# A change to a kernel

A Trainium2 kernel in raw Bass. Each change is traced through the code before it is run; then its result is given, and at the end why.

## The inputs

From the reference program:

~~~python
D_MODEL = 1024
BATCH = 1
SEQ = 512
DEPTH = 1
DEC_BATCH = 8
DEC_SEQ = 16
PAST_LEN = 256
CHUNK = 64
Q_BLOCK = 128
ROPE_THETA = 10000.0
EPS = 1e-6
RET_HEADS = 4
RET_DK = D_MODEL // RET_HEADS
RET_DV = 2 * RET_DK
RET_W_QK = RET_HEADS * RET_DK
RET_W_V = RET_HEADS * RET_DV
DIFF_HEADS = 8
DIFF_DH = D_MODEL // (2 * DIFF_HEADS)
DIFF_DV = 2 * DIFF_DH
DIFF_W_QK = DIFF_HEADS * 2 * DIFF_DH
DIFF_W_V = DIFF_HEADS * DIFF_DV
N_BRANCHES = 2
IN_COLS = 2 * RET_W_QK + 2 * RET_W_V + 2 * DIFF_W_QK + DIFF_W_V + N_BRANCHES * D_MODEL
N_GROUPS = 4
EXPERTS_PER_GROUP = 4
N_EXPERTS = N_GROUPS * EXPERTS_PER_GROUP
TOP_K = 2
D_EXPERT = 512
kernel_name = 'hybrid_retention_diffattn_hmoe_stream_step'
~~~

The reference program's inputs, by name, type and shape:

~~~text
x_prompt: float32 [1, 512, 1024]
x_sample: float32 [8, 16, 1024]
c_prompt: float32 [1, 1024]
c_sample: float32 [8, 1024]
cache_diff_k: float32 [1, 8, 256, 8, 128]
cache_diff_v: float32 [1, 8, 256, 8, 128]
state_ret: float32 [1, 8, 4, 256, 512]
w_ada: float32 [1, 1024, 6144]
b_ada: float32 [1, 6144]
norm1_g: float32 [1, 1024]
w_in: float32 [1, 1024, 11264]
diff_qnorm_g: float32 [1, 64]
diff_knorm_g: float32 [1, 64]
diff_lambda_q1: float32 [1, 64]
diff_lambda_k1: float32 [1, 64]
diff_lambda_q2: float32 [1, 64]
diff_lambda_k2: float32 [1, 64]
diff_subln_g: float32 [1, 128]
w_br_ret: float32 [1, 2048, 1024]
w_br_diff: float32 [1, 1024, 1024]
w_out: float32 [1, 1024, 1024]
norm2_g: float32 [1, 1024]
w_group: float32 [1, 1024, 4]
b_group: float32 [1, 4]
w_expert_router: float32 [1, 1024, 16]
b_expert: float32 [1, 16]
w1: float32 [1, 16, 1024, 512]
w3: float32 [1, 16, 1024, 512]
w2: float32 [1, 16, 512, 1024]
~~~

## The kernel

This version passes the check below. Parts that the changes do not touch are left out, as marked.

~~~python
import math
from contextlib import ExitStack
from typing import NamedTuple
import numpy as np
import concourse.bass as bass
from concourse import mybir
F32 = mybir.dt.float32
F32R = mybir.dt.float32r
I32 = mybir.dt.int32
BF16 = mybir.dt.bfloat16
ALU = mybir.AluOpType
ACT = mybir.ActivationFunctionType
AX = mybir.AxisListType.X
P = 128
D_MODEL = 1024
SEQ = 512
DEC_B = 8
DEC_L = 16
PAST = 256
CHUNK = 64
EPS = 1e-6
NT = (SEQ + DEC_B * DEC_L) // P
NP_T = SEQ // P
KT = D_MODEL // P
RH, RDK, RDV = 4, 256, 512
DH, DDH, DDV = 8, 64, 128
LAM_INIT = 0.8 - 0.6 * math.exp(0.0)
N_EXP = 16
D_EXP = 512
CAP = P
# ... lines 31 to 33 left out
W = 512
NEG = -1e30
T_DEC, T_SMP, T_KDEC, T_KROW, T_QDEC = 0, 512, 640, 644, 646
# ... lines 37 to 39 left out
        self.nc, self.at, self.end = nc, start, end
    def __call__(self, name, shape, dt, at=None):
# ... lines 42 to 49 left out
    def __init__(self, eng, sem, base=0):
        self.eng, self.sem, self.base, self.n = eng, sem, base, 0
# ... lines 52 to 65 left out
def bc(ap, shape):
    return ap.broadcast_to(shape)
# ... lines 68 to 83 left out
    for _ in range(3):
# ... lines 85 to 96 left out
        before = [0] * NT
# ... lines 98 to 105 left out
def retention_order():
    pieces, banks, jobs = [], [], []
# ... lines 108 to 112 left out
    for h in range(RH + 1):
        first = f"QK{h}" if h < RH else "GR0"
# ... lines 115 to 127 left out
        ad, sp = unit()
# ... lines 129 to 138 left out
def phase_r(nc, io, K):
# ... lines 140 to 146 left out
    with ExitStack() as ctx:
        sem = lambda name: K.semaphore("r_" + name)
# ... lines 149 to 152 left out
        sb = Map(nc, K.phase_base, K.sbuf_end)
        K.acc_ret = sb("acc_ret", [P, NT, D_MODEL], F32)
        K.after_acc_ret = sb.at
# ... lines 156 to 158 left out
        gate = sb("r_gate", [P, NT, RDV], F32)
# ... lines 160 to 196 left out
        X = ctx.enter_context(nc.psum_tensor("r_X", [P, W], F32))
# ... lines 198 to 212 left out
        sumsq, var_done, std_done, oT_hi_done, gated, gr_done, fin = map(
            sem, ("sumsq", "var_done", "std_done", "oT_hi_done", "gated", "gate_ret_done", "acc_done"))
        block = ctx.enter_context(nc.Block())
        w_in, w_ada = io["w_in"][0], io["w_ada"][0]
# ... lines 217 to 254 left out
        def _(sp):
# ... lines 256 to 410 left out
        def _(pool):
# ... lines 412 to 418 left out
            for name in weights:
                h = int(name[-1])
                for p in range(4 if name != "DK0" else 3):
                    split_lo(name, p)
                    if name[0] == "G" and name[1] != "R" and p == 0:
# ... lines 424 to 434 left out
                        row, by = qk[:, NP_T, 1], tab[:, T_KROW:T_KROW + 1]
# ... lines 436 to 450 left out
        def _(act):
# ... lines 452 to 490 left out
            def squares(h, t):
                bank, base = (X, RH * 0) if t == NP_T else (pj[t], 0)
# ... lines 493 to 525 left out
            for h in range(RH + 1):
                first = f"QK{h}" if h < RH else "GR0"
# ... lines 528 to 593 left out
        def _(dve):
# ... lines 595 to 653 left out
                dve.tensor_copy(qkT[:, :, t * P:(t + 1) * P], job_bank("T", h, t)[:].rearrange("p (k c) -> p k c", c=P)) \
# ... lines 655 to 663 left out
                dve.scalar_tensor_tensor(S[:, u % 8], S[:, u % 8], K.g16[:, h:h + 1], job_bank("U", h, u)[:], ALU.mult, ALU.add) \
# ... lines 665 to 758 left out
        def _(pe):
# ... lines 760 to 840 left out
            def spread(u):
                job_taken(pe, "AD", u)
                out = small("SP", u)
                pe.matmul(out[0:9, 0:UW], sel[:, 0:9], mod[:, u % 2], start=True, stop=True).then_inc(sm_done, 1)
# ... lines 845 to 981 left out
            hT = (K.hT_hi, K.hT_lo)
# ... lines 983 to 1002 left out
DIFF_GROUPS = ("K0", "V0", "Q1", "K1", "V1", "GD0", "GD1", "BR0", "BR1")
# ... lines 1004 to 1013 left out
        self.first, self.period = ((84, 4), (194, 3))[i]
# ... lines 1015 to 1017 left out
        self.bank = (((0, 1, 2, 0, 1), (2, 0, 1, 2, 0)), ((1,) * NT, (0, 1, 2, 0, 1)))[i]
# ... lines 1019 to 1030 left out
    def stream(self, h, after, every=4, count=DEC_B):
# ... lines 1032 to 1050 left out
class Jobs:
    def __init__(self, halves):
        self.number, self.bank, self.turn = {}, {}, {}
# ... lines 1054 to 1057 left out
        for h in range(STEPS * len(DIFF_GROUPS)):
            for at in halves:
# ... lines 1060 to 1073 left out
                if some(at.turned(h)):
                    add(2, "A", i, at.turned(h))
# ... lines 1076 to 1078 left out
                    add(0, "K", i, at.keys_turned(h), 0)
                    add(1, "K", i, at.keys_turned(h), 1)
                if some(at.s_scored(h)):
# ... lines 1082 to 1087 stand in the diff
    def __init__(self, nc, io, K, ctx, banks):
        self.io, self.K = io, K
        sem = lambda name: K.semaphore("m_" + name)
        many = lambda name, n: [sem(f"{name}{i}") for i in range(n)]
        base, hT, wt = K.phase_base, K.hT_at, K.wts_at
        piece = lambda name, at, dt=F32: nc.alloc_sbuf_tensor_at("m_" + name, [P, 2, W], dt, offset=at)
        row = lambda name, at: nc.alloc_sbuf_tensor_at("m_" + name, [P, D_MODEL], F32, offset=at)
        at = [base + 49152 + 4096 * p for p in range(3)] + [base + 88064]
        self.raw0 = [piece(f"raw_first{p}", at[p]) for p in range(4)]
        self.lo0 = [piece(f"lo_first{p}", at[p], F32R) for p in range(4)]
        self.hi0 = [piece(f"hi_first{p}", base + 4096 * p, F32R) for p in range(4)]
# ... lines 1099 to 1110 stand in the diff
        last_aT = tuple(sb(f"m_aT_last_{n}", [P, 4, P], F32R) for n in ("hi", "lo"))
        sb = Map(nc, base + 32768, base + 40960)
        self.su = sb("m_su", [P, W], F32)
        self.aT_hi = sb("m_aT_hi", [P, 4, P], F32R)
        self.aT_lo = sb("m_aT_lo", [P, 4, P], F32R)
        self.aT = [(self.aT_hi, self.aT_lo)] * (N_EXP - 1)
# ... lines 1117 to 1122 stand in the diff
        self.wv = sb("m_wv", [P, 2, NT], F32)
# ... lines 1124 to 1129 stand in the diff
        self.tok_in = sb("m_tok_in", [P, NT, 2], F32)
        self.tok = nc.alloc_sbuf_tensor_at("m_tok", [P, NT, 2], BF16, offset=sb.at)
        assert sb.at + 32 <= K.sbuf_end
        self.oh = [nc.alloc_sbuf_tensor_at(f"m_oh{e}", [P, NT, P], BF16, offset=hi_at[6 + e // 3] + 1280 * (e % 3)) for e in range(N_EXP)]
        self.U, self.V, self.Y, self.T, self.AT, self.X = banks[0], banks[1], banks[2:4], banks[4:6], banks[6], banks[7]
# ... lines 1135 to 1137 left out
        self.oh_done, self.slots_done, self.slots_taken = map(sem, ("chosen", "slots_done", "slots_taken"))
        self.xe_zero, self.go, self.xe_in, self.consts, self.tok_done = sem("xe_zero"), sem("pool_goes_on"), many("xe_in", 2), sem("consts_in"), sem("tok_done")
        self.link = sem("dve_link")
        self.t_done, self.t_hi, self.t_lo, self.su_done, self.a_done, self.at_done, self.at_hi, self.at_lo = map(
# ... lines 1142 to 1147 stand in the diff
        return eng.value_load(self.K.rounds[0:1, 0:1], min_val=1, max_val=5)
    def source(self, n):
        if n < 4:
            w, e, p = "w1", 0, n
        else:
# ... lines 1153 to 1155 left out
            if n >= first_piece("W3", N_EXP - 1):
# ... lines 1157 to 1166 left out
    def piece_used(self, r, n):
        return self.used, r * PIECES + n + 1
# ... lines 1169 to 1172 left out
    def chosen(self, r, e):
        return self.oh_done, r * N_EXP + e + 1
# ... lines 1175 to 1185 stand in the diff
        for m in range(PIECES):
            yield m, (m - 4) // 12, (m - 4) % 12
# ... lines 1188 to 1190 left out
    def run_sp(self, sp):
        io = self.io
        R = self.rounds(sp)
        with sp.Fori(0, R) as r:
            for n in range(4, PIECES):
                e = (n - 28) // 12
                if n >= 28 and (n - 28) % 12 == 0:
                    self.send_y(sp, r, e)
                if n == 8:
# ... lines 1200 to 1208 stand in the diff
                sp.dma_start(out, self.K.x1[:, t]).then_inc(self.out, 16)
            sp.wait_ge(self.out, r * (NT * 16) + NT * 16)
            sp.sem_inc(self.stored, 1)
    def send_y(self, sp, r, e):
        sp.wait_ge(self.y_taken, r * (2 * N_EXP) + 2 * e + 2)
        sp.dma_start(self.io["yg"][e * P:(e + 1) * P], self.yst[e % 2][:]).then_inc(self.y_out[e % 2], 16)
# ... lines 1215 to 1220 stand in the diff
                pool.wait_ge(*self.list_taken(r, e))
                if e >= 2:
                    pool.wait_ge(self.t_done, r * (2 * N_EXP) + 2 * (e - 2) + 2)
                pool.sem_inc(self.go, 1)
                pool.indirect_dma_start(
                    out=self.xe[e % 2][:], out_offset=None, in_=self.io["xg"][0:NT * P, :],
                    in_offset=bass.IndirectOffsetOnAxis(ap=self.si[:, e:e + 1], axis=0),
# ... lines 1228 to 1238 stand in the diff
                        in_offset=bass.IndirectOffsetOnAxis(ap=self.ci[:, a, t:t + 1], axis=0),
                        bounds_check=N_EXP * CAP - 1, oob_is_err=False).then_inc(self.gath[t], 16)
    def run_act(self, act):
        R = self.rounds(act)
        with act.Fori(0, R) as r:
            def high_part(n):
                act.wait_ge(*self.piece_loaded(r, n))
                if n - RING >= 4:
                    act.wait_ge(*self.piece_used(r, n - RING))
                if n == 10:
                    act.wait_ge(self.slots_done, r * N_EXP + N_EXP)
                act.activation(self.hi[self.slot(n)][:], self.raw[self.slot(n)][:], ACT.Copy).then_inc(self.hi_done, 1)
            def take_x(e):
                for k in range(2):
                    act.wait_ge(self.t_done, r * (2 * N_EXP) + 2 * e + k + 1)
                    act.activation(self.xT[e % 2][0][:, 4 * k:4 * k + 4], self.T[k][:].rearrange("p (k c) -> p k c", c=P), ACT.Copy) \
                       .then_inc(self.t_hi, 1)
            def swish(e):
                act.wait_ge(*self.piece_used(r, first_piece("W1", e) + 3))
                if e:
                    act.wait_ge(self.at_done, r * N_EXP + e)
                act.activation(self.su[:], self.U[:], ACT.Silu).then_inc(self.su_done, 1)
            def take_y(e, j):
# ... lines 1262 to 1268 stand in the diff
            take_x(0)
            for m, e, i in self.steps():
# ... lines 1271 to 1274 left out
                if e >= 0:
# ... lines 1276 to 1286 left out
                    else:
                        if i == 2:
                            take_a(e)
# ... lines 1290 to 1317 stand in the diff
                do(dve.tensor_tensor(self.wv[:], self.K.wgt[:], ok, ALU.mult))
                dve.tensor_tensor(self.ci[:], slot, ok, ALU.mult).then_inc(self.ci_done, 1)
            def low_part(n):
                s = self.slot(n)
                dve.wait_ge(self.hi_done, r * (PIECES - 4) + n - 4 + 1)
                dve.tensor_tensor(self.lo[s][:], self.raw[s][:], self.hi[s][:].bitcast(F32), ALU.subtract).then_inc(self.lo_done, 1)
            def choose(e):
                dve.tensor_tensor(self.oh[e][:], bc(self.iota[:].unsqueeze(1), [P, NT, P]),
                                  bc(self.posm[:, :, e:e + 1], [P, NT, P]), ALU.is_equal).then_inc(self.oh_done, 1)
# ... lines 1327 to 1332 stand in the diff
                    dve.wait_ge(self.t_hi, r * (2 * N_EXP) + 2 * e + k + 1)
                    dve.tensor_tensor(self.xT[e % 2][1][:, s], self.T[k][:].rearrange("p (k c) -> p k c", c=P),
                                      self.xT[e % 2][0][:, s].bitcast(F32), ALU.subtract).then_inc(self.t_lo, 1)
            def multiply(e):
                dve.wait_ge(self.su_done, r * N_EXP + e + 1)
                dve.wait_ge(*self.piece_used(r, first_piece("W3", e) + 3))
                dve.tensor_tensor(self.su[:], self.su[:], self.V[:], ALU.mult).then_inc(self.a_done, 1)
            def take_a(e):
                dve.wait_ge(self.at_hi, r * N_EXP + e + 1)
                dve.tensor_tensor(self.aT[e][1][:], self.AT[:].rearrange("p (k c) -> p k c", c=P), self.aT[e][0][:].bitcast(F32), ALU.subtract) \
# ... lines 1343 to 1355 left out
            for m, e, i in self.steps():
                if m == 2:
                    take_x(1)
                if e >= 0:
# ... lines 1360 to 1364 left out
                        take_a(e)
                    if i == 8 and e + 2 < N_EXP:
                        take_x(e + 2)
                    if e == 1 and i == 2:
                        find_rows()
                if m + LEAD < PIECES:
# ... lines 1371 to 1384 stand in the diff
        K = self.K
        R = self.rounds(pe)
        with pe.Fori(0, R) as r:
# ... lines 1388 to 1398 left out
            def turn_x(e):
# ... lines 1400 to 1402 left out
                for k in range(2):
# ... lines 1404 to 1406 left out
                    last.then_inc(self.t_done, 1)
# ... lines 1408 to 1420 left out
                last.then_inc(self.used, 1)
            def down(e, p):
# ... lines 1423 to 1428 stand in the diff
                    k = 2 * (p % 2) + kk
                    last = mm3(pe, self.Y[j][:], self.aT[e][0][:, k], self.aT[e][1][:, k], hi[:, kk], lo[:, kk], k == 0, k == 3)
# ... lines 1431 to 1446 left out
            LAST = N_EXP - 1
            for e in range(LAST):
# ... lines 1449 to 1458 left out
                if e + 1 < LAST:
                    turn_x(e + 2)
                else:
                    third(LAST)
                pe.wait_ge(self.at_lo, r * N_EXP + e + 1)
                for p in range(4):
                    if e + 1 == LAST and p == 2:
                        turn_a(LAST)
                    down(e, p)
# ... lines 1468 to 1473 stand in the diff
    SCALE = DDH ** -0.5
    KEYS = PAST + P
    halves = (Attention(0), Attention(1))
    jobs = Jobs(halves)
    with ExitStack() as ctx:
        sem = lambda name: K.semaphore("d_" + name)
        many = lambda name, n: [sem(f"{name}{i}") for i in range(n)]
        raw, lo, hi = K.ring
        sb = Map(nc, K.wts_at + 32768, K.wts_at + 49152)
# ... lines 1483 to 1486 left out
        sb = Map(nc, K.after_acc_ret, K.sbuf_end)
        o0 = sb("d_o0", [P, NT, W], F32, at=K.phase_base)
        v1 = sb("d_v1", [P, NT, W], F32, at=K.phase_base + NT * W * 4)
        at = sb.at
        qT0, kT0 = (sb(f"d_{n}T0", [P, HH, NT * P], F32) for n in "qk")
        sg = sb("d_sg", [P, NT, D_MODEL], F32, at=at)
        at = sb.at
        qT1, kT1 = (sb(f"d_{n}T1", [P, HH, NT * P], F32) for n in "qk")
        oT1 = [sb(f"d_oT1_{n}", [P, HH, NT * P], F32R, at=at + j * HH * NT * P * 4) for j, n in enumerate(("hi", "lo"))]
        at = sb.at
        v0 = sb("d_v0", [P, NT, W], F32)
        o1 = sb("d_o1", [P, NT, W], F32, at=at)
        at = sb.at
# ... lines 1500 to 1503 left out
        at = sb.at
        AT = sb("d_AT", [P, HH, P], F32)
# ... lines 1506 to 1519 left out
        at = K.phase_base + 8192
        rope = sb("d_rope", [P, NT, 2, 32], F32, at=at + 12288)
        NE, NG, EG = N_EXP, 4, 4
        base = K.phase_base
        sb = Map(nc, K.hT_at, K.phase_base)
# ... lines 1525 to 1528 left out
        sb = Map(nc, K.wts_at + 32768, K.wts_at + 49152)
        mT.append([sb("g_mT_hi1", [P, KT, P], F32R), sb("g_mT_lo1", [P, KT, P], F32R)])
        h2T = [sb(f"g_h2T{i}", [P, KT, P], F32) for i in range(2)]
        K.h2 = sb("g_h2", [P, NT, D_MODEL], F32, at=base + 20480)
        sb = Map(nc, base + 40960, base + 61440)
        squares = sb("g_squares", [P, W], F32)
        gated = sb("g_gated", [P, 2, W], F32)
        sb = Map(nc, base + 61440, base + 71680)
        gt1 = sb("g_gt1", [P, 2, D_MODEL], F32)
        sb = Map(nc, base + 71680, base + 92160)
        mods = sb("g_mods", [P, 2, 2, D_MODEL], F32)
        sb = Map(nc, base + 92160, K.sbuf_end)
        K.x1 = sb("g_x1", [P, NT, D_MODEL], F32)
        K.wgt = sb("g_wgt", [P, 2, NT], F32)
        K.rounds = sb("g_rounds", [P, 4], I32)
# ... lines 1544 to 1550 left out
        A = sb("g_A", [P, 2, NT, NE], F32)
        Atot = sb("g_Atot", [P, NE], F32)
        Asum = sb("g_Asum", [P, NT, NE], F32)
        prod = sb("g_prod", [P, NT, NE], F32)
        gst = sb("g_st", [P, 6, 8], F32)
        K.after_small = sb.at
        sb = Map(nc, at + 16384, at + 20480)
        gains = sb("d_gains", [P, 2, DDH], F32)
        lv = sb("d_lv", [P, 4, DDH], F32)
        sb = Map(nc, at + 20480, at + 24576)
# ... lines 1561 to 1563 left out
        B = [ctx.enter_context(nc.psum_tensor(f"d_B{i}", [P, W], F32)) for i in range(3)]
# ... lines 1565 to 1582 left out
        moe = Experts(nc, io, K, ctx, pj + B)
        block = ctx.enter_context(nc.Block())
        w_in = io["w_in"][0]
        group = RING_GROUPS.index
        kind = lambda t: 0 if t < NP_T else 1
        half_of = lambda j: slice(j * W, (j + 1) * W)
        LAST = len(DIFF_GROUPS) + 1
# ... lines 1590 to 1605 left out
        def piece_used(eng, name, p):
            if p < 3:
                eng.wait_ge(used, 3 * group(name) + p + 1)
            else:
                bank_done(eng, name, NT - 1)
# ... lines 1611 to 1629 left out
        def _(sp):
# ... lines 1631 to 1665 left out
            for s in range(STEPS * len(DIFF_GROUPS)):
# ... lines 1667 to 1698 left out
                if name == "BR1" and m == 0:
                    load_out(2)
                    job_done(sp, "O", 1, NT - 1)
                    sp.dma_start(gt1[:, 0], bc(io["mods"][0, 0, 0:1], [P, D_MODEL])).then_inc(gt1_in, 16)
                    for b in range(DEC_B):
                        sp.dma_start(gt1[b * DEC_L:(b + 1) * DEC_L, 1], bc(io["mods"][0, 0, b + 1:b + 2], [DEC_L, D_MODEL])).then_inc(gt1_in, 16)
                if name == "BR1" and m == 5:
                    load_out(3)
                    sp.dma_start(K.x1[:, 0:NP_T], io["x_prompt"][0].rearrange("(t p) d -> p t d", p=P)).then_inc(x_in, 16)
                    sp.dma_start(K.x1[:, NP_T], io["x_sample"].rearrange("b l d -> (b l) d")).then_inc(x_in, 16)
# ... lines 1709 to 1720 left out
            sp.dma_start(br[:, NG:20], io["b_expert"].broadcast_to([P, NE])).then_inc(small_in, 16)
            sp.dma_start(tri[:], io["tri"]).then_inc(small_in, 16)
            sp.dma_start(rk[:], io["ranks"].broadcast_to([P, 24])).then_inc(small_in, 16)
            sp.dma_start(moe.iota[:], io["places"].broadcast_to([P, P])).then_inc(moe.consts, 16)
            sp.dma_start(moe.tok_in[:], io["tokens"]).then_inc(moe.consts, 16)
            for t in range(NT):
                sp.wait_ge(h2_done, 2 * t + 2)
                sp.dma_start(io["xg"][t * P:(t + 1) * P], K.h2[:, t]).then_inc(moe.h2_out, 16)
            sp.dma_start(moe.gt2[:, 0], bc(io["mods"][0, 3, 0:1], [P, D_MODEL])).then_inc(moe.gt2_in, 16)
            for b in range(DEC_B):
                sp.dma_start(moe.gt2[b * DEC_L:(b + 1) * DEC_L, 1], bc(io["mods"][0, 3, b + 1:b + 2], [DEC_L, D_MODEL])).then_inc(moe.gt2_in, 16)
            moe.run_sp(sp)
        @block.gpsimd
        def _(pool):
# ... lines 1735 to 1750 left out
            def low_part_out(p):
# ... lines 1752 to 1754 left out
                pool.tensor_tensor(lo[:, p], raw[:, p], hi[:, p].bitcast(F32), ALU.subtract).then_inc(lo_done, 1)
            for i in range(2):
                block_q(i)
            for q in range(4):
                pool.wait_ge(o_hi_done, q + 1)
                pool.tensor_tensor(o_lo[:, q], o_raw[:, q], o_hi[:, q].bitcast(F32), ALU.subtract).then_inc(o_lo_done, 1)
# ... lines 1761 to 1763 left out
            for p in range(4):
                pool.wait_ge(moe.hi0_done, p + 1)
                pool.tensor_tensor(moe.lo0[p][:], moe.raw0[p][:], moe.hi0[p][:].bitcast(F32), ALU.subtract).then_inc(moe.lo0_done, 1)
# ... lines 1767 to 1772 stand in the diff
            def split_hi(name, p):
                act.wait_ge(loaded[p], 16 * (group(name) + (p == 3)))
                act.activation(hi[:, p], raw[:, p], ACT.Copy).then_inc(hi_done, 1)
            def take_rows(i, a):
                if i and a:
                    act.wait_ge(krow_out, 32)
                for t in range(NT):
                    if (i, a) != (0, 0):
                        bank_done(act, "QK"[a] + str(i), t)
                    act.activation(rows[a][:, t], pj[t][:], ACT.Copy).then_inc(pj_free[t], 1)
# ... lines 1783 to 1794 left out
            def take_T(i, a, t):
# ... lines 1796 to 1798 left out
                act.activation((qT, kT)[a][i][:, :, t * P:(t + 1) * P], job_bank("T", i, a, t)[:].rearrange("p (h c) -> p h c", c=P),
                               ACT.Copy).then_inc(job_free("T", i, a, t), 1)
# ... lines 1801 to 1809 left out
            def take_A(i, u):
# ... lines 1811 to 1814 left out
                act.activation(AT[:, 0:nk // P].rearrange("p b c -> p (b c)"), job_bank("A", i, u)[:, 0:nk], ACT.Copy) \
                   .then_inc(job_free("A", i, u), 1)
            def square_o(i, n, x):
                job_taken(act, *(("P", i, n) if n < U else ("V", i, n - U)))
                if i * (U + 4) + n:
                    act.wait_ge(osq, i * (U + 4) + n)
                act.activation(junk[:], x, ACT.Square, accum_out=so[:, 0, n:n + 1]).then_inc(osq, 1)
            def take_keys(i, b):
                for k in range(2):
# ... lines 1824 to 1826 left out
                    act.activation(kcT[:, :, k * P:(k + 1) * P], job_bank("K", i, b, k)[:].rearrange("p (h c) -> p h c", c=P),
                                   ACT.Copy).then_inc(job_free("K", i, b, k), 1)
# ... lines 1829 to 1951 left out
        def _(dve):
            links = Links(dve, link)
            def do(ins):
                links(ins)
                links.sync()
# ... lines 1957 to 2019 left out
            def take_o(i, u):
                t, h, _ = unit_of(u)
# ... lines 2022 to 2025 left out
                dve.tensor_scalar(o[i][:, t, h * P:(h + 1) * P], job_bank("P", i, u)[:, 0:P], sm[:, u % 4, 6:7], None, ALU.mult) \
# ... lines 2027 to 2050 left out
                dve.tensor_copy(o[i][:, NP_T, j * P:(j + 1) * P], job_bank("V", i, j)[:, 0:P]).then_inc(job_free("V", i, j), 1)
# ... lines 2052 to 2144 left out
            def add_out(t, j):
# ... lines 2146 to 2152 left out
                dve.tensor_tensor(x, x, gated[:, j], ALU.add).then_inc(x1_done, 1)
            def norm_x(t):
# ... lines 2155 to 2157 left out
                dve.tensor_scalar(gst[:, 2, c], gst[:, 4, c], 1.0 / D_MODEL, EPS, ALU.mult, ALU.add).then_inc(x1_var, 1)
                dve.wait_ge(x1_std, t + 1)
                rsqrt_steps(dve, links, gst[:, 5, c], gst[:, 2, c], gst[:, 3, c], gst[:, 4, c])
                for a in range(2):
                    h = K.h2[:, t, half_of(a)]
                    do(dve.scalar_tensor_tensor(h, K.x1[:, t, half_of(a)], gst[:, 5, c], mods[:, kind(t), 1, half_of(a)], ALU.mult, ALU.mult))
                    dve.tensor_tensor(h, h, mods[:, kind(t), 0, half_of(a)], ALU.add).then_inc(h2_done, 1)
# ... lines 2165 to 2199 left out
            dve.tensor_tensor(s4[:, 0], L[:, :, 0:NG], four(s1[:, 0]), ALU.subtract).then_inc(shifted, 1)
# ... lines 2201 to 2208 left out
            dve.tensor_tensor(s1[:, 4], s1[:, 2], s1[:, 1], ALU.subtract).then_inc(shifted, 1)
            for a, H in ((0, H1), (1, H2)):
                links(dve.tensor_tensor(grid(A[:, a]), by_group(G4), by_place(H), ALU.mult))
            dve.wait_ge(moe.consts, 32)
            dve.tensor_copy(moe.tok[:], moe.tok_in[:]).then_inc(moe.tok_done, 1)
            dve.wait_ge(total_done, 1)
            do(dve.tensor_reduce(s1[:, 0, 0:1], B[0][:, 0:NE], AX, ALU.max))
            do(dve.tensor_tensor(prod[:, 0, 0:4], bc(s1[:, 0, 0:1], [P, 4]), rk[:, 20:24], ALU.is_gt))
            do(dve.tensor_reduce(s1[:, 0, 1:2], prod[:, 0, 0:4], AX, ALU.add))
            dve.tensor_scalar(K.rounds[:, 0:1], s1[:, 0, 1:2], 1.0, None, ALU.add).then_inc(moe.rounds_done, 1)
            R = moe.rounds(dve)
# ... lines 2220 to 2226 stand in the diff
                do(dve.tensor_reduce(eid, prod, AX, ALU.add))
                dve.wait_ge(exp_done, 2)
                do(dve.tensor_reduce(s1[:, 3], s4[:, 1], AX, ALU.add))
                do(dve.reciprocal(s1[:, 3], s1[:, 3]))
                do(dve.tensor_scalar(s1[:, 6], s1[:, 5], 1.0, None, ALU.add))
# ... lines 2232 to 2237 stand in the diff
        def _(pe):
            def small(*job):
                b, n = jobs.bank[job], jobs.turn[job]
# ... lines 2241 to 2243 left out
            def turn_rows(i, a, t):
                pe.wait_ge(roped, norm_index(i, a) * NT + t + 1)
                out = small("T", i, a, t)
# ... lines 2247 to 2261 left out
            def turn(i, u):
                nk = unit_of(u)[2]
                pe.wait_ge(A_done, i * U + u + 1)
# ... lines 2265 to 2460 left out
def constants():
# ... lines 2462 to 2472 left out
    pos = np.concatenate([np.arange(SEQ), np.tile(PAST + np.arange(DEC_L), DEC_B)]).astype(f)
# ... lines 2474 to 2512 left out
def setup(nc):
    K = type("K", (), {})()
    K.sbuf_end = nc.sbuf_usable_end if not callable(nc.sbuf_usable_end) else nc.sbuf_usable_end()
    base = nc.sbuf_base if not callable(nc.sbuf_base) else nc.sbuf_base()
    sb = Map(nc, (base + 31) // 32 * 32, K.sbuf_end)
    return K, sb
def program(nc, io, stop=None):
    with ExitStack() as ctx:
        K, sb = setup(nc)
        def semaphore(name):
            K.taken.append(nc.alloc_semaphore(name))
            return K.taken[-1]
        K.semaphore = semaphore
        K.ident = sb("ident", [P, P], F32)
        K.g16 = sb("g16", [P, RH], F32)
        K.pj = [ctx.enter_context(nc.psum_tensor(f"pj{i}", [P, W], F32)) for i in range(NT)]
        K.wts_at = sb.at
        K.ring = (nc.alloc_sbuf_tensor_at("ring_raw", [P, 4, 2, W], F32, offset=K.wts_at),
                  nc.alloc_sbuf_tensor_at("ring_lo", [P, 4, 2, W], F32R, offset=K.wts_at),
                  nc.alloc_sbuf_tensor_at("ring_hi", [P, 4, 2, W], F32R, offset=K.wts_at + 16384))
        sb.at = K.hT_at = K.wts_at + 49152
        K.hT_hi = sb("hT_hi", [P, KT, NT * P], F32R)
        K.hT_lo = sb("hT_lo", [P, KT, NT * P], F32R)
        K.phase_base = sb.at
# ... lines 2537 to 2560 left out
    io = {name: nc.dram_tensor(name, a.shape, mybir.dt.from_np(a.dtype), kind="ExternalInput").ap() for name, a in arrays.items()}
# ... lines 2562 to 2566 left out
~~~

## The check

Each version is built for the chip and then run in the instruction-level simulator with its race detector on. The run must end, and the outputs must be finite and agree with the reference within bounds. A version can fail by a data race, a semaphore race, a deadlock, NaN or inf, wrong values, a read of memory that it has not written, or a refusal by the build. The simulator fills memory that was never written with NaN and refuses most reads of bytes that still belong to an earlier tile.

## Change 1, to the kernel above

~~~diff
--- before.py
+++ after.py
@@ -1082,6 +1082,7 @@
                     add(2, "C", i, at.s_scored(h))
 RING, LEAD, EARLY, PIECES = 12, 4, 12, 12 * N_EXP
 BIG = float(1 << 20)
+BY_PE = (1, 2, 3)
 def first_piece(kind, e):
     return {"W1": 12 * e - 4 if e else 0, "W3": 12 * e + (4 if e < N_EXP - 1 else 0), "W2": 12 * e + (12 if e < N_EXP - 2 else 16 if e < N_EXP - 1 else 8)}[kind]
 class Experts:
@@ -1099,12 +1100,15 @@
         at = [hT + 4096 * i for i in range(8)] + [wt + 4096 * i for i in range(4)]
         self.raw = [piece(f"raw{i}", at[i]) for i in range(RING)]
         self.lo = [piece(f"lo{i}", at[i], F32R) for i in range(RING)]
-        self.gx = [[row(f"gx{a}_{t}", at[a * NT + t]) for t in range(NT)] for a in range(2)]
+        gx_at = [at[8:12] + at[0:1]]
         hi_at = [wt + 16384 + 4096 * i for i in range(4)] + [base + 16384] + [base + 71680 + 4096 * i for i in range(4)] \
             + [base + 20480 + 4096 * i for i in range(3)]
         self.hi = [piece(f"hi{i}", hi_at[i], F32R) for i in range(RING)]
+        gx_at.append(hi_at[8:12] + hi_at[0:1])
+        self.gx = [[row(f"gx{a}_{t}", gx_at[a][t]) for t in range(NT)] for a in range(2)]
         sb = Map(nc, hT + 32768, hT + 40960)
         self.xe = [sb(f"m_xe{i}", [P, D_MODEL], F32) for i in range(2)]
+        self.ot = [nc.alloc_sbuf_tensor_at(f"m_ot{i}", [P, NT, P], F32R, offset=hT + 32768 + 4096 * i) for i in range(2)]
         sb = Map(nc, wt + 32768, wt + 49152)
         self.xT = [[sb(f"m_xT{i}_{n}", [P, KT, P], F32R) for n in ("hi", "lo")] for i in range(2)]
         sb = Map(nc, wt + 32768, wt + 36864)
@@ -1117,6 +1121,8 @@
         self.aT.append(last_aT)
         sb = Map(nc, base + 40960, base + 49152)
         self.yst = [sb(f"m_yst{i}", [P, D_MODEL], F32) for i in range(2)]
+        self.y_hi = [nc.alloc_sbuf_tensor_at(f"m_y_hi{i}", [P, D_MODEL], F32R, offset=base + 40960 + 4096 * i) for i in range(2)]
+        self.y_lo = [nc.alloc_sbuf_tensor_at(f"m_y_lo{i}", [P, D_MODEL], F32R, offset=wt + 40960 + 4096 * i) for i in range(2)]
         sb = Map(nc, base + 61440, base + 71680)
         self.gt2 = sb("m_gt2", [P, 2, D_MODEL], F32)
         self.cf = sb("m_cf", [P, 5, 2, NT], F32)
@@ -1124,6 +1130,10 @@
         self.ci = sb("m_ci", [P, 2, NT], I32)
         self.si = sb("m_si", [P, N_EXP], I32)
         self.prod = sb("m_prod", [P, 2, NT, N_EXP], F32)
+        self.idx = sb("m_idx", [P, 2, NT], F32)
+        self.w_tok = sb("m_w_tok", [P, NT, 2], F32)
+        self.w_slot = sb("m_w_slot", [P, 2, 2], F32)
+        self.w_table = io["acc_ret_d"][0].rearrange("t (n c) -> (t n) c", c=2)[0:NT * P]
         sb = Map(nc, K.after_small, K.sbuf_end)
         self.iota = sb("m_iota", [P, P], F32)
         self.posm = sb("m_posm", [P, NT, N_EXP], F32)
@@ -1142,6 +1152,10 @@
             sem, ("x_turned", "x_hi", "x_lo", "su_done", "a_done", "a_turned", "a_hi", "a_lo"))
         self.y_taken, self.y_out, self.ci_done, self.gath = sem("y_taken"), many("y_out", 2), sem("rows_found"), many("gathered", NT)
         self.weighed, self.summed, self.gated, self.added_up = map(sem, ("weighed", "summed", "gated", "added_up"))
+        self.idx_done, self.w_tok_done, self.w_tok_out, self.w_zero, self.w_in = map(
+            sem, ("places_kept", "token_weights", "token_weights_out", "slot_weights_zero", "slot_weights_in"))
+        self.ot_done, self.y_lo_done, self.spread, self.unspread, self.whole = map(
+            sem, ("spreads_set", "y_lo", "spread", "banks_read", "whole"))
         self.gt2_in, self.out, self.stored, self.h2_out = sem("gt2_in"), sem("rows_out"), sem("round_stored"), sem("h2_out")
     def rounds(self, eng):
         eng.wait_ge(self.rounds_done, 1)
@@ -1175,11 +1189,15 @@
     def rows_in(self, r, e):
         return self.xe_in[e % 2], r * (8 * N_EXP) + e // 2 * 16 + 16
     def y_stored(self, r, e):
-        return self.y_out[e % 2], r * (8 * N_EXP) + e // 2 * 16 + 16
+        return self.y_out[e % 2], r * (8 * (N_EXP - 2)) + e // 2 * 16 + 16
     def added(self, r, t):
         return self.added_up, r * NT + t + 1
     def list_taken(self, r, e):
         return self.slots_taken, r * 4 + (e if e < 2 else 2 if e < EARLY else 3) + 1
+    def spread_banks(self, t):
+        return (self.U, self.V) if t in (0, 4) else (self.T[0], self.T[1]) if t == 1 else (self.AT, self.X) if t == 2 else (self.Y[0], self.Y[1])
+    def row_home_free(self, r, t):
+        return self.piece_used(r, first_piece("W3", N_EXP - 1) + t)
     def list_bank(self, e):
         return self.AT if e < 2 else self.X
     def steps(self):
@@ -1200,9 +1218,10 @@
                     sp.wait_ge(*self.rows_in(r, 0))
                 if n - RING >= 4:
                     sp.wait_ge(*self.piece_used(r, n - RING))
+                if n == 52:
+                    sp.wait_ge(self.w_tok_done, r + 1)
+                    sp.dma_start(self.w_table.rearrange("(t p) c -> p t c", p=P), self.w_tok[:]).then_inc(self.w_tok_out, 16)
                 sp.dma_start(self.raw[self.slot(n)][:], self.source(n)).then_inc(self.loaded[self.slot(n)], 16)
-            for e in range(N_EXP - 2, N_EXP):
-                self.send_y(sp, r, e)
             for t in range(NT):
                 sp.wait_ge(*self.added(r, t))
                 out = io["o_y_p"][0, t * P:(t + 1) * P] if t < NP_T else io["o_y_s"].rearrange("b l d -> (b l) d")
@@ -1215,6 +1234,7 @@
     def run_pool(self, pool):
         R = self.rounds(pool)
         pool.wait_ge(self.xe_zero, 2)
+        pool.wait_ge(self.w_zero, 1)
         pool.wait_ge(self.h2_out, 16 * NT)
         with pool.Fori(0, R) as r:
             def fetch(e):
@@ -1228,11 +1248,25 @@
                     bounds_check=NT * P - 1, oob_is_err=False).then_inc(self.xe_in[e % 2], 16)
             for e in range(N_EXP):
                 fetch(e)
+                if e == 8:
+                    pool.wait_ge(self.w_tok_out, r * 16 + 16)
+                    pool.sem_inc(self.go, 1)
+                    for i in range(2):
+                        pool.indirect_dma_start(
+                            out=self.w_slot[:, i], out_offset=None, in_=self.w_table,
+                            in_offset=bass.IndirectOffsetOnAxis(ap=self.si[:, N_EXP - 2 + i:N_EXP - 1 + i], axis=0),
+                            bounds_check=NT * P - 1, oob_is_err=False).then_inc(self.w_in, 16)
+            pool.wait_ge(self.idx_done, r + 1)
+            for i in range(2):
+                pool.wait_ge(self.t_done, r * (2 * N_EXP) + 2 * (N_EXP - 2 + i) + 2)
+                pool.tensor_tensor(self.ot[i][:], bc(self.iota[:].unsqueeze(1), [P, NT, P]),
+                                   bc(self.idx[:, i].unsqueeze(2), [P, NT, P]), ALU.is_equal).then_inc(self.ot_done, 1)
             pool.wait_ge(self.ci_done, r + 1)
-            for e in range(N_EXP - 2, N_EXP):
+            for e in range(N_EXP - 4, N_EXP - 2):
                 pool.wait_ge(*self.y_stored(r, e))
-            pool.sem_inc(self.go, 1)
             for t in range(NT):
+                pool.wait_ge(*self.row_home_free(r, t))
+                pool.sem_inc(self.go, 1)
                 for a in range(2):
                     pool.indirect_dma_start(
                         out=self.gx[a][t][:], out_offset=None, in_=self.io["yg"][:, :],
@@ -1262,7 +1296,15 @@
                 act.wait_ge(*self.piece_used(r, first_piece("W2", e) + 2 * j + 1))
                 if e >= 2:
                     act.wait_ge(*self.y_stored(r, e - 2))
-                act.activation(self.yst[e % 2][:, j * W:(j + 1) * W], self.Y[j][:], ACT.Copy).then_inc(self.y_taken, 1)
+                i = e - (N_EXP - 2)
+                if i < 0:
+                    act.activation(self.yst[e % 2][:, j * W:(j + 1) * W], self.Y[j][:], ACT.Copy).then_inc(self.y_taken, 1)
+                else:
+                    act.wait_ge(self.w_in, r * 32 + 32)
+                    act.activation(self.y_hi[i][:, j * W:(j + 1) * W], self.Y[j][:], ACT.Copy, scale=self.w_slot[:, i, i:i + 1]).then_inc(self.y_taken, 1)
+            def weigh_rows(t):
+                act.wait_ge(self.gath[t], r * 32 + 32)
+                act.activation(self.gx[0][t][:], self.gx[0][t][:], ACT.Copy, scale=self.wv[:, 0, t:t + 1]).then_inc(self.weighed, 1)
             def take_a(e):
                 act.wait_ge(self.at_done, r * N_EXP + e + 1)
                 act.activation(self.aT[e][0][:], self.AT[:].rearrange("p (k c) -> p k c", c=P), ACT.Copy).then_inc(self.at_hi, 1)
@@ -1290,28 +1332,32 @@
                             take_y(e - 1, 0)
                         if i == 4:
                             take_y(e - 1, 1)
+                        if i == 5:
+                            act.wait_ge(self.ci_done, r + 1)
+                            weigh_rows(0)
+                            weigh_rows(1)
                         if i == 6:
                             take_y(e, 0)
                 if m + LEAD < PIECES:
                     high_part(m + LEAD)
             take_y(N_EXP - 1, 1)
-            act.wait_ge(self.ci_done, r + 1)
-            for t in range(NT):
-                act.wait_ge(self.gath[t], r * 32 + 32)
-                act.activation(self.gx[0][t][:], self.gx[0][t][:], ACT.Copy, scale=self.wv[:, 0, t:t + 1]).then_inc(self.weighed, 1)
+            for t in range(2, NT):
+                weigh_rows(t)
     def run_dve(self, dve, R, weigh):
         kind = lambda t: 0 if t < NP_T else 1
         with dve.Fori(0, R) as r:
-            LINKS = 16
+            LINKS = 19
             links = Links(dve, self.link, r * LINKS)
             def do(ins):
                 links(ins)
                 links.sync()
             def find_rows():
                 ok, slot, inside, pos, eid = (self.cf[:, i] for i in range(5))
-                weigh(do, self.prod[:], self.posm[:], pos, eid)
+                weigh(do, self.prod[:], self.posm[:], pos, eid, self.w_tok[:], self.w_tok_done)
                 do(dve.tensor_scalar(ok, pos, -BIG, None, ALU.is_ge))
                 do(dve.tensor_scalar(inside, pos, -BIG + CAP, None, ALU.is_lt))
+                do(dve.tensor_tensor(ok, ok, inside, ALU.mult))
+                do(dve.tensor_scalar(inside, eid, float(N_EXP - 2), None, ALU.is_lt))
                 do(dve.tensor_tensor(ok, ok, inside, ALU.mult))
                 do(dve.tensor_scalar(pos, pos, BIG, None, ALU.add))
                 do(dve.scalar_tensor_tensor(slot, eid, float(CAP), pos, ALU.mult, ALU.add))
@@ -1327,6 +1373,9 @@
             def take_slots(first, end):
                 dve.wait_ge(self.slots_done, r * N_EXP + end)
                 dve.tensor_scalar(self.si[:, first:end], self.list_bank(first)[:, first:end], 1024.0, None, ALU.add).then_inc(self.slots_taken, 1)
+                if end == N_EXP:
+                    dve.scalar_tensor_tensor(self.idx[:], bc(self.list_bank(first)[:, N_EXP - 2:N_EXP].unsqueeze(2), [P, 2, NT]), -BIG,
+                                             bc(self.tok_in[:, :, 0].unsqueeze(1), [P, 2, NT]), ALU.add, ALU.subtract).then_inc(self.idx_done, 1)
             def take_x(e):
                 for k in range(2):
                     s = slice(4 * k, 4 * k + 4)
@@ -1371,14 +1420,45 @@
                     low_part(m + LEAD)
             assert links.n == LINKS, links.n
             dve.wait_ge(self.gt2_in, 16 * (1 + DEC_B))
-            for t in range(NT):
-                g, x = self.gx[0][t][:], self.K.x1[:, t]
+            def low_y(i, j):
+                s = slice(j * W, (j + 1) * W)
+                dve.wait_ge(self.y_taken, r * (2 * N_EXP) + 2 * (N_EXP - 2 + i) + j + 1)
+                dve.scalar_tensor_tensor(self.y_lo[i][:, s], self.Y[j][:], self.w_slot[:, i, i:i + 1], self.y_hi[i][:, s].bitcast(F32),
+                                         ALU.mult, ALU.subtract).then_inc(self.y_lo_done, 1)
+            def sum_rows(t):
+                g = self.gx[0][t][:]
                 dve.wait_ge(self.weighed, r * NT + t + 1)
                 dve.scalar_tensor_tensor(g, self.gx[1][t][:], self.wv[:, 1, t:t + 1], g, ALU.mult, ALU.add).then_inc(self.summed, 1)
-                dve.wait_ge(self.summed, r * NT + t + 1)
-                dve.tensor_tensor(g, g, self.gt2[:, kind(t)], ALU.mult).then_inc(self.gated, 1)
-                dve.wait_ge(self.gated, r * NT + t + 1)
+            def finish(t):
+                g, x, gate, banks = self.gx[0][t][:], self.K.x1[:, t], self.gt2[:, kind(t)], self.spread_banks(t)
+                dve.wait_ge(self.spread, r * NT + t + 1)
+                if t not in BY_PE:
+                    dve.wait_ge(self.summed, r * NT + t + 1)
+                for j in range(2):
+                    s = slice(j * W, (j + 1) * W)
+                    if t in BY_PE:
+                        dve.tensor_tensor(g[:, s], banks[j][:], gate[:, s], ALU.mult).then_inc(self.unspread, 1)
+                    else:
+                        dve.tensor_tensor(g[:, s], banks[j][:], g[:, s], ALU.add).then_inc(self.unspread, 1)
+                dve.wait_ge(self.unspread, r * (2 * NT) + 2 * t + 2)
+                if t not in BY_PE:
+                    at = r * (NT - len(BY_PE)) + sum(n not in BY_PE for n in range(t)) + 1
+                    dve.tensor_tensor(g, g, gate, ALU.mult).then_inc(self.gated, 1)
+                    dve.wait_ge(self.gated, at)
                 dve.tensor_tensor(x, x, g, ALU.add).then_inc(self.added_up, 1)
+            low_y(0, 0)
+            low_y(0, 1)
+            sum_rows(0)
+            sum_rows(1)
+            low_y(1, 0)
+            low_y(1, 1)
+            sum_rows(2)
+            finish(0)
+            sum_rows(3)
+            finish(1)
+            sum_rows(4)
+            for t in range(2, NT):
+                finish(t)
             dve.wait_ge(self.stored, r + 1)
             dve.tensor_scalar(self.posm[:], self.posm[:], -float(CAP), None, ALU.add).then_inc(self.posm_done, 1)
     def run_pe(self, pe):
@@ -1423,6 +1503,8 @@
                 n, j = first_piece("W2", e) + p, p // 2
                 if e and p % 2 == 0:
                     pe.wait_ge(self.y_taken, r * (2 * N_EXP) + 2 * (e - 1) + p // 2 + 1)
+                if e == LAST and p % 2 == 0:
+                    pe.wait_ge(self.y_lo_done, r * 4 + p // 2 + 1)
                 pe.wait_ge(*self.piece_low(r, n))
                 hi, lo = self.hi[self.slot(n)], self.lo[self.slot(n)]
                 for kk in range(2):
@@ -1468,6 +1550,31 @@
             pe.wait_ge(self.at_lo, r * N_EXP + N_EXP)
             for p in range(4):
                 down(LAST, p)
+            def spread(i, t):
+                pe.wait_ge(self.ot_done, r * 2 + i + 1)
+                pe.wait_ge(self.y_lo_done, r * 4 + 2 * i + 2)
+                for j, bank in enumerate(self.spread_banks(t)):
+                    s = slice(j * W, (j + 1) * W)
+                    pe.matmul(bank[:], self.ot[i][:, t], self.y_hi[i][:, s], start=(i == 0), stop=False)
+                    last = pe.matmul(bank[:], self.ot[i][:, t], self.y_lo[i][:, s], start=False, stop=(i == 1))
+                if i:
+                    last.then_inc(self.spread, 1)
+            def add_rows(t):
+                pe.wait_ge(self.summed, r * NT + t + 1)
+                for j, bank in enumerate(self.spread_banks(t)):
+                    pe.matmul(bank[:], K.ident[:], self.gx[0][t][:, j * W:(j + 1) * W], start=False, stop=False)
+            for t in range(3):
+                spread(0, t)
+            for t in range(NT):
+                if t == 3:
+                    pe.wait_ge(self.y_lo_done, r * 4 + 4)
+                if t == 4:
+                    pe.wait_ge(self.unspread, r * (2 * NT) + 2)
+                if t >= 3:
+                    spread(0, t)
+                if t in BY_PE:
+                    add_rows(t)
+                spread(1, t)
 def phase_d(nc, io, K):
     HH = 4
     U = UNITS
@@ -1767,6 +1874,7 @@
             pool.wait_ge(w_done, 2 * NT)
             for i in range(2):
                 pool.memset(moe.xe[i][:], 0.0).then_inc(moe.xe_zero, 1)
+            pool.memset(moe.w_slot[:], 0.0).then_inc(moe.w_zero, 1)
             moe.run_pool(pool)
         @block.scalar
         def _(act):
@@ -2220,7 +2328,7 @@
             dve.wait_ge(pos_done, 1)
             dve.scalar_tensor_tensor(moe.posm[:], Asum[:, 0:NT], -BIG, B[1][:, 0:NT * NE].rearrange("p (t e) -> p t e", e=NE), ALU.mult, ALU.add) \
                .then_inc(moe.posm_done, 1)
-            def weigh(do, prod, posm, pos, eid):
+            def weigh(do, prod, posm, pos, eid, w_tok, w_tok_done):
                 do(dve.tensor_tensor(prod, A[:], both(posm), ALU.mult))
                 do(dve.tensor_reduce(pos, prod, AX, ALU.add))
                 do(dve.tensor_tensor(prod, A[:], bc(rk[:, 4:20].unsqueeze(1).unsqueeze(1), [P, 2, NT, NE]), ALU.mult))
@@ -2232,6 +2340,9 @@
                 do(dve.reciprocal(s1[:, 6], s1[:, 6]))
                 do(dve.tensor_tensor(K.wgt[:, 0], s1[:, 6], s1[:, 3], ALU.mult))
                 do(dve.tensor_tensor(K.wgt[:, 1], K.wgt[:, 0], s1[:, 5], ALU.mult))
+                late = prod[:, :, :, NE - 2:NE]
+                do(dve.tensor_tensor(late, A[:, :, :, NE - 2:NE], bc(K.wgt[:].unsqueeze(3), [P, 2, NT, 2]), ALU.mult))
+                dve.tensor_tensor(w_tok, late[:, 0], late[:, 1], ALU.add).then_inc(w_tok_done, 1)
             dve.wait_ge(moe.h2_out, 16 * NT)
             moe.run_dve(dve, R, weigh)
         @block.tensor
~~~

### Trace

1. Hunks in order.
- `BY_PE = (1, 2, 3)` is added.
- `gx[0]` moves to `at[8:12] + at[0:1]` and `gx[1]` to `hi_at[8:12] + hi_at[0:1]`.
- `ot[i]` lies over `xe[i]`, `y_hi[i]` over `yst[i]`, and `y_lo[i]` at wt+40960+4096i.
- Small tiles `idx`, `w_tok`, `w_slot`, the DRAM view `w_table` and ten semaphores are new.
- `y_stored` counts 14 experts. `spread_banks` and `row_home_free` are added.
- SP stores `w_tok` at n == 52 and drops the last two `send_y` calls.
- Pool fetches `w_slot`, builds `ot` and gates each gather.
- ACT scales experts 14 and 15 and weighs rows 0 and 1 at i == 5.
- DVE gets LINKS 19, the `eid` < 14 mask, `idx`, `low_y`, `sum_rows` and `finish`.
- PE waits `y_lo_done` in `down(LAST)`, then runs `spread` and `add_rows`.
- Pool memsets `w_slot`; `weigh` writes `w_tok`.

2. Homes of `gx`. Is a ring piece still live there? n == 10 guards the `oh` tiles that start at `hi_at[6]`, so slot(n) is (n-4)%12. First pieces for expert 15 are W1 176, W3 180, W2 188, and W2 of expert 14 is 184. `row_home_free` waits for pieces 180 to 184, which occupy slots 8, 9, 10, 11, 0. Those are exactly the five homes, in both lists. No later piece lands in them: 185 to 191 use slots 1 to 7. The next round's loads follow SP's `added` waits.

3. Overlays. `ot[i]` is 5·128·4 = 2560 bytes inside a 4096-byte `xe[i]`. Pool waits `t_done` 30 and 32, so both turns of experts 14 and 15 are complete. `y_lo[0]` and `y_lo[1]` cover `xT[1]` hi and lo, used by expert 15. DVE reaches `low_y` after `multiply(15)`, which waited for the last W3 piece, hence for PE's last read of `xT[1]`. `last_aT` ends at wt+36864, below. `y_hi[i]` covers `yst[i]`, and `take_y` waits `y_stored(e-2)`, so the DMAs of 12 and 13 have left it.

4. `y_stored`: SP sends at n = 28 through 184, experts 0 to 13, seven per parity, 112 increments per round. The new base 8·14 is 112. Pool waits 12 and 13 before the gathers; ACT's spacing keeps one send per parity in flight.

5. Does Pool read `si[:, 14:16]` too early at e == 8? `fetch(8)` requires only `slots_taken` r*4+3, while those columns are released by the fourth increment. The added `w_tok_out` wait goes back to SP's `w_tok_done` wait and to DVE's `find_rows` at e == 1, i == 2, m = 18. ACT required all 16 `slots_done` at n == 10. The lines that place the last `take_slots` are left out. `fetch(8)` also needs `t_done` 14, late in the weight stream. Nothing printed shows the list being taken later than that, so the concern stays small and unproven.

6. Weights. `late` is `A` times `wgt` on columns 14 and 15; the sum over both choices is `w_tok`. DMA writes 640 rows of two floats, and the gather picks the row of each slot's token. `w_slot[:, i, i:i+1]` is the right expert column. Empty slots have `si` 1024, out of bounds, leaving the memset zero or an older finite value. `w_in` gets 32 per round and is awaited at the full 32, as the Trainium skill's DMA page demands. The declaration of `acc_ret_d` is left out.

7. One-hot values. `posm` and `iota` are both offset by -BIG. `idx` is list - BIG - `tok_in[:, :, 0]`. `tok` is BF16 and two columns sum to token-1024, so an exact split puts 128t-1024 in one column and p in the other. With the base in column 0, `idx` is -BIG + (token-128t), matching only in its own tile. An empty slot gives -BIG + 1024-128t, at least 512 above, with no match. All values are exact below 2^24. The column order sits in left-out lines.

8. Masking. Entries of experts 14 and 15 get `ok` 0, so `ci` is 0 and `wv` is 0; row 0 of `yg` is written. Unwritten `yg` rows are never gathered. Links: one new `do` in `weigh` and two in `find_rows` make 16 + 3 = 19.

9. PSUM. U and V (tile 0), T (tile 1), AT and X (tile 2) were read before `at_lo` 16 or `ot_done`; `ot_done` follows `idx_done`, DVE's last read of X. Tile 3 takes Y after `y_lo_done` r*4+4, behind ACT's `y_taken`. Tile 4 reuses U and V after `unspread` r*10+2. Each bank gets one start=True matmul from i = 0 and everything after uses start=False; no second group opens in the bank, so the skill's `has_written` rule is met. `add_rows(3)` comes after `spread(0, 3)`.

10. Does ACT at i == 5 block a producer it needs? m is 189, so no `high_part` remains. `gath[0]` and `gath[1]` need pieces 180 and 181, `y_stored(13)` and `ci_done`, none behind this point. `take_y(14, ·)` already ran, so `low_y(0, ·)` can release `down(15)`. ACT then takes 15. DVE runs `sum_rows(0)`, `sum_rows(1)`, `low_y(1, ·)`, `sum_rows(2)`, `finish(0)`. `finish(0)` needs spread 1, which needs only `y_lo_done` 4 and `ot_done` 2. PE then needs summed 2, 3 and 4; the fourth comes just after `finish(0)`. Tile 4's `unspread` comes from `finish(0)`. No cycle.

11. `finish` counters. `unspread` rises 2 per tile, 10 per round. `gated` rises for tiles 0 and 4, targets r*2+1 and r*2+2. DVE overwrites `g` of tiles 1 to 3 only after the spread increment, behind PE's read of `g`. Every product through SBUF on DVE has a wait, as the skill requires for same-engine reads.

12. Space in the 10240-byte map: 8192 + 200 + 40 + 40 + 64 + 640 plus 96 new is 9272; padding each to 32 gives 9408. It fits. The `w_slot` memset touches old `o1` bytes, behind `w_done` 2·NT, whose increments are left out; `gt1` already needed the O jobs finished. Operands are legal: Pool reads and writes only SBUF, and each DVE operation has one PSUM tensor.

13. Forecast: the riskiest new access is Pool's early read of `si[:, 14:16]`, closed through `pool.wait_ge(self.w_tok_out, r * 16 + 16)` if DVE takes the last list before `find_rows`. Every printed count and overlay agrees, so a pass is expected, with residual doubt from left-out lines.

Verdict before the run: it passes the check (chance of passing: 77 in 100).

### Result

The version was refused by the build.

~~~text
AssertionError: tensor_tensor on nc.gpsimd: is_equal with in0 dt.float32, in1 dt.float32 and out dt.float32r has no Pool-engine datapath: with a floating-point out the Pool engine runs only pow, or add, subtract and mult on floating-point inputs (neuron-cc: NCC_IBIR766 "the Pool engine only supports pow/add/subtract/mult for float TensorTensor", or NCC_IXCG966 / NCC_IXCG083 when in0 is a 32- or 64-bit integer); use nc.vector.tensor_tensor
  line 2650, in program: phase(nc, io, K)
  line 1840, in phase_d: @block.gpsimd
  line 1878, in _: moe.run_pool(pool)
  line 1262, in run_pool: pool.tensor_tensor(self.ot[i][:], bc(self.iota[:].unsqueeze(1), [P, NT, P]),
~~~

## Trying a fix

The message refuses `is_equal` in `tensor_tensor` on `nc.gpsimd`, with `in0` and `in1` float32 and `out` float32r: with a floating-point output, Pool runs only `pow`, `add`, `subtract` and `mult`. Its program line 1262 is the one-hot build that the change adds to `run_pool`: `iota` and `idx` are F32 and `ot` is F32R. A repair that keeps this `tensor_tensor` needs an engine that compares and still gives `ot_done` two increments per round, after `idx_done` and after `t_done` reaches 30 and 32. VectorE fits: `choose` already compares there, and it already writes F32R tiles. DVE writes `idx` itself, and the `idx_done` wait orders its own read after that write. After `low_y(0, 1)` the build holds back neither bank read that `down(LAST, p)` awaits. The other printed Pool `tensor_tensor` calls subtract.

~~~diff
--- before.py
+++ after.py
@@ -1257,9 +1257,4 @@
                             in_offset=bass.IndirectOffsetOnAxis(ap=self.si[:, N_EXP - 2 + i:N_EXP - 1 + i], axis=0),
                             bounds_check=NT * P - 1, oob_is_err=False).then_inc(self.w_in, 16)
-            pool.wait_ge(self.idx_done, r + 1)
-            for i in range(2):
-                pool.wait_ge(self.t_done, r * (2 * N_EXP) + 2 * (N_EXP - 2 + i) + 2)
-                pool.tensor_tensor(self.ot[i][:], bc(self.iota[:].unsqueeze(1), [P, NT, P]),
-                                   bc(self.idx[:, i].unsqueeze(2), [P, NT, P]), ALU.is_equal).then_inc(self.ot_done, 1)
             pool.wait_ge(self.ci_done, r + 1)
             for e in range(N_EXP - 4, N_EXP - 2):
@@ -1449,4 +1444,9 @@
             low_y(0, 0)
             low_y(0, 1)
+            dve.wait_ge(self.idx_done, r + 1)
+            for i in range(2):
+                dve.wait_ge(self.t_done, r * (2 * N_EXP) + 2 * (N_EXP - 2 + i) + 2)
+                dve.tensor_tensor(self.ot[i][:], bc(self.iota[:].unsqueeze(1), [P, NT, P]),
+                                  bc(self.idx[:, i].unsqueeze(2), [P, NT, P]), ALU.is_equal).then_inc(self.ot_done, 1)
             sum_rows(0)
             sum_rows(1)
~~~

The comparison leaves Pool, and `ot_done` keeps its counts. PE turns experts 14 and 15 before `down(LAST, p)`, so the DVE waits on `t_done` close no cycle. `spread` still follows the last DVE read of X through `ot_done`. No tile or link is added. The build refusal hid everything later: the early `si[:, 14:16]` read, the overlays and the values remain unrun, and some rest on left-out lines. Chance of passing: 73 in 100.

The patched version passed the check.

The pass confirms that the compare builds on DVE and that its counts, overlays and values hold in the simulator; the patched version was not run on a chip. The patch cures the fault for the check. It gives up building the spreads on Pool beside DVE's work. Placing them before `low_y(0, 0)` would also satisfy the waits, but `down(LAST, p)`, which waits for `y_lo_done`, would then be ordered after both compares. The early `si[:, 14:16]` read drew no objection; no run tested it alone.

## Why change 1 failed

The rule comes from the message: the operation and the dtypes together decide whether Pool accepts a `tensor_tensor`. Before the change, the printed Pool arithmetic was all subtraction, a permitted operation even with an F32R output, and the compare in `choose(e)` was issued on DVE. The builder asserts while `phase_d` is being built, before any wait or value matters.

On a chip. The build refuses this version, so no program exists and nothing reaches a chip.

The trace in hindsight. Step 12 went wrong: "Operands are legal: Pool reads and writes only SBUF". It checked the memory side and the PSUM operand count, but assumed that Pool has every ALU operation. Step 3 had even computed the bytes of `ot[i]` and its waits without looking at `ALU.is_equal`.

The printed code shows the engine, the operation and both dtypes. It also shows a contrast: the Pool computes there are memsets and subtracts, while the existing `is_equal` in `choose(e)` is on DVE. That is a prompt to check, and someone who knew the builder's operation list would have had the answer.

Step 9 also misstates a count. "Each bank gets one start=True matmul" is false for U and V, which tiles 0 and 4 both open in a round. What orders the second opening is `pe.wait_ge(self.unspread, r * (2 * NT) + 2)`, which the same step quotes. The later steps do not depend on the slip.

Step 5 calls `t_done` 14 "late in the weight stream", which is also false. The turn of expert 6 is `turn_x(e + 2)` at e = 4, before the W2 pieces 60 to 63 of 192, so it comes about a third of the way through. That weakens the step's support for an early read of `si[:, 14:16]` being safe, but the refusal does not turn on it, and the patched version passed with that read unchanged.

To carry over. When a change puts a `tensor_tensor` on the Pool engine, check the ALU operation together with the input and output dtypes, as well as the memories. With a floating-point output the builder accepts only pow, or add, subtract and mult on floating-point inputs, so a compare such as `is_equal` is refused.
